# A change to a kernel

A Trainium2 kernel in Tile for eight cores. Each change is traced through the code before it is run; then its result is given, and at the end why.

## The inputs

From the reference program:

~~~python
D_MODEL = 1024
BATCH = 1
SEQ = 256
DEPTH = 2
ATTN_HEAD_DIM = 64
ATTN_HEADS = D_MODEL // 256
ATTN_V_DIM = 2 * ATTN_HEAD_DIM
ATTN_QK_WIDTH = ATTN_HEADS * 2 * ATTN_HEAD_DIM
ATTN_V_WIDTH = ATTN_HEADS * ATTN_V_DIM
Q_BLOCK = 128
ROPE_THETA = 10000.0
SSM_GROUP_CH = 16
SSM_GROUPS = D_MODEL // 32
SSM_WIDTH = SSM_GROUPS * SSM_GROUP_CH
SSM_STATE = 64
SSM_DT_MIN = 1e-3
SSM_DT_MAX = 1e-1
N_BRANCHES = 2
OFF_K = ATTN_QK_WIDTH
OFF_V = OFF_K + ATTN_QK_WIDTH
OFF_U = OFF_V + ATTN_V_WIDTH
OFF_G = OFF_U + SSM_WIDTH
IN_WIDTH = OFF_G + N_BRANCHES * D_MODEL
D_FF = 256 * ((8 * D_MODEL // 3 + 255) // 256)
N_EXPERTS = 8
TOP_K = 2
MOE_BLOCK = 256
RMS_EPS = 1e-6
kernel_name = "hybrid_diffattn_s5_moe_encoder"
~~~

The reference program's inputs, by name, type and shape, before any split over the cores:

~~~text
x: bfloat16 [1, 256, 1024]
norm_mix: bfloat16 [2, 1024]
w_in: bfloat16 [2, 1024, 4096]
attn_lambda: bfloat16 [2, 4, 64]
attn_subln: bfloat16 [2, 128]
ssm_lam_re: bfloat16 [2, 2, 32, 64]
ssm_lam_im: bfloat16 [2, 2, 32, 64]
ssm_log_dt: bfloat16 [2, 2, 32]
ssm_b_re: bfloat16 [2, 2, 32, 64, 16]
ssm_b_im: bfloat16 [2, 2, 32, 64, 16]
ssm_c_re: bfloat16 [2, 2, 32, 16, 64]
ssm_c_im: bfloat16 [2, 2, 32, 16, 64]
ssm_d: bfloat16 [2, 512]
w_glu: bfloat16 [2, 512, 512]
w_branch: bfloat16 [2, 2, 512, 1024]
w_out: bfloat16 [2, 1024, 1024]
norm_ffn: bfloat16 [2, 1024]
ffn_w1: bfloat16 [1, 1024, 2816]
ffn_w3: bfloat16 [1, 1024, 2816]
ffn_w2: bfloat16 [1, 2816, 1024]
moe_router: bfloat16 [1, 1024, 8]
moe_w1: bfloat16 [1, 8, 1024, 2816]
moe_w3: bfloat16 [1, 8, 1024, 2816]
moe_w2: bfloat16 [1, 8, 2816, 1024]
norm_final: bfloat16 [1024]
~~~

## The kernel

This version passes the check below. Parts that the changes do not touch are left out, as marked.

~~~python
import math
from collections import deque
from contextlib import ExitStack
import numpy as np
import ml_dtypes
import concourse.bass as bass
import concourse.tile as tile
from concourse import mybir
BF = mybir.dt.bfloat16
F32 = mybir.dt.float32
ALU = mybir.AluOpType
ACTF = mybir.ActivationFunctionType
AX = mybir.AxisListType
NK = 73
TWO_PI = 6.283185
MAGIC = 12582912.0
EPS = 1e-6
def input_shard_spec():
    ab = ("core_a", "core_b", "hbm")
    return {
        "x": (None, ab, None),
        "ssm_lam_re": (None, None, ab, None),
# ... lines 23 to 28 left out
        "ssm_d": (None, ab),
        "w_branch": (None, None, None, ab),
        "w_out": (None, ab, None),
        "ffn_w1": (None, None, ab),
# ... lines 33 to 38 left out
def _consts():
# ... lines 40 to 65 left out
    cb = np.concatenate([ident, tri, ones], axis=1).astype(ml_dtypes.bfloat16)
    return cf, rope, cb
def kernel(tc, ins, outs):
    nc = tc.nc
    V, A, G, S, P = nc.vector, nc.scalar, nc.gpsimd, nc.sync, nc.tensor
# ... lines 71 to 74 left out
    RG = [list(range(8))]
    W0, W1, W2, W3 = 2, 3, 6, 8
    with ExitStack() as st:
        st.enter_context(tc.manual_schedule())
        cst = st.enter_context(tc.sbuf_pool(name="cst", bufs=1))
        big = st.enter_context(tc.sbuf_pool(name="big", bufs=1))
        ovl = st.enter_context(tc.sbuf_pool(name="ovl", bufs=1))
        wk = st.enter_context(tc.sbuf_pool(name="wk", bufs=1))
        exb = st.enter_context(tc.sbuf_pool(name="exb", bufs=1))
# ... lines 84 to 86 left out
        def mmps(shape, dt=F32, name="mm"):
            return ps.tile(shape, dt, name=name, tag="mm")
        xb = wk.tile([128, 256], BF, name="xb")
        S.dma_start(out=xb[:], in_=ins["x"].rearrange("o j (fq f) -> (o j fq) f", fq=4))
        cf = cst.tile([128, cf_np.shape[1]], F32, name="cf")
        cb = cst.tile([128, 384], BF, name="cb")
        A.preload_act_table(ACTF.Exp)
        onesf = wk.tile([128, 128], F32, name="onesf")
        V.memset(onesf[:], 1.0)
        neghalf = cst.tile([128, 1], F32, name="neghalf")
        V.memset(neghalf[:], -0.5)
        wd = cst.tile([128, 512], BF, name="wd")
# ... lines 99 to 101 left out
        G.affine_select(out=b3, in_=o3, pattern=[[-4, 32], [0, 4]], compare_op=ALU.is_ge, fill=0.0, base=0, channel_multiplier=1)
        G.affine_select(out=b3, in_=b3, pattern=[[4, 32], [0, 4]], compare_op=ALU.is_ge, fill=0.0, base=3, channel_multiplier=-1)
        G.affine_select(out=cb[:, 0:128], in_=onesf[:], pattern=[[-1, 128]], compare_op=ALU.is_equal, fill=0.0, base=0, channel_multiplier=1)
        econ = cst.tile([128, 1], F32, name="econ")
        G.memset(econ[:], math.e)
        def gain(src, name, eng=S):
            t = cst.tile([128, 256], BF, name=name)
            ap = src.rearrange("(fq f) -> fq f", fq=4)
            apb = bass.AP(ap.tensor, ap.offset, [[0, 32], [256, 4], [1, 256]])
            return t, (lambda: eng.dma_start(out=t[:], in_=apb))
        g_mix, g_ffn = [None, None], [None, None]
        g_mix[0], ld_ = gain(ins["norm_mix"][0], "gmix0", S)
        ld_()
        dm = pd.tile([128, 512], F32, name="dm")
        def warm(n_):
            for i_ in range(n_):
                P.matmul(dm[:], wd[:, 0:128], wd[:], start=True, stop=True)
        def smps(shape, dt=F32, name="sm"):
            return pq.tile(shape, dt, name=name, tag="sm")
        raw = []
        def load_raw(l, go, go2):
            pr = wk.tile([8, 128], BF, name=f"pr{l}")
            ld = wk.tile([4, 2], BF, name=f"ld{l}")
            dd = wk.tile([2, 32], BF, name=f"dd{l}")
            bt = wk.tile([128, 2, 4, 16], BF, name=f"bt{l}")
            ct = wk.tile([64, 2, 128], BF, name=f"ct{l}")
            raw.append((pr, ld, dd, bt, ct))
            go(S.dma_start, out=pr[0:4, :], in_=ins["ssm_lam_re"][l].rearrange("d (pair g) p -> (d pair) (g p)", g=2))
            go(S.dma_start, out=pr[4:8, :], in_=ins["ssm_lam_im"][l].rearrange("d (pair g) p -> (d pair) (g p)", g=2))
            go(S.dma_start, out=ld[:], in_=ins["ssm_log_dt"][l].rearrange("d (pair g) -> (d pair) g", g=2))
            for ri, ncn in enumerate(("ssm_c_re", "ssm_c_im")):
                cs = ins[ncn][l].rearrange("d (pair g) h p -> g (d pair) h p", g=2)
                for g in range(2):
                    go2(S.dma_start, out=ct[:, ri, 64 * g:64 * g + 64], in_=cs[g])
            for ri, nb in enumerate(("ssm_b_re", "ssm_b_im")):
                go2(S.dma_start, out=bt[:, ri], in_=ins[nb][l].rearrange("d (pair g) p h -> (g p) (d pair) h", g=2))
            go2(S.dma_start, out=dd[:], in_=ins["ssm_d"][l].rearrange("(pair c) -> pair c", pair=2))
            go2(S.dma_start, out=lamt[l][:], in_=ins["attn_lambda"][l].partition_broadcast(128))
            if l == 0:
                go2(S.dma_start, out=subln[:], in_=ins["attn_subln"].rearrange("l e -> e l"), allow_slow_non_contiguous=True)
        lamt = [cst.tile([128, 4, 64], BF, name=f"lamt{l}") for l in range(2)]
        subln = cst.tile([128, 2], BF, name="subln")
        raw_late = []
        load_raw(0, lambda f, **k: f(**k), lambda f, **k: raw_late.append((f, k)))
        xn_r = [exb.tile([128, 8, 256], BF, name=f"xn_r{i}") for i in range(2)]
        rs_r = [exb.tile([128, 8, 256], BF, name=f"rs_r{i}") for i in range(2)]
        a_r = [exb.tile([128, 8, 128], BF, name="a_r")] * 2
        s_r = [exb.tile([128, 4, 256], BF, name="s_r")] * 2
        h_r = xn_r[1][:].rearrange("p a f -> p (a f)")
        g_r = exb.tile([128, 2], F32, name="g_r")
        o_r = xn_r[0]
        souts = [t[:] for t in (*xn_r, *rs_r, a_r[0], s_r[0], g_r)]
        xn_r = [xn_r[0], xn_r[1], xn_r[0]]
        rs_r = rs_r * 2
        cc = st.enter_context(tc.collective(replica_groups=RG, shared_outs=souts, sems=14))
        sems = list(cc.sems)
        def exchange(dst, src, dst_tile, **pat):
            sem = sems.pop(0)
            inc = cc.remote_dma_broadcast_einops(dst, src, remote_sem=sem, **pat)
            return lambda: cc.wait_inc(sem, inc, acquire=[dst_tile[:]])
        pid = S.partition_id()
        head = pid // 2
        half = pid % 2
        SYNC = mybir.DependencyInfo(mybir.DependencyClass.Sync, mybir.DependencyReason.DATA)
        pending = deque()
        def release(n, marker):
            for _ in range(n):
                if pending:
                    d = pending.popleft()()
                    tc.add_manual_dep(d.ins, marker.ins.name, SYNC, reason="load window")
        def defer(fn, *a, **k):
            pending.append(lambda: fn(*a, **k))
        NC1, NC2 = 256, 256 + 4 * NK + 128
        xcur = wk.tile([128, 256], F32, name="x0", tag="xcur", bufs=2)
        blk = cf[:, 0:128]
        mult = cf[:, NC1:NC1 + 4 * NK].rearrange("p (c k) -> p c k", c=4)
        ey = cf[:, NC2 - 128:NC2].rearrange("p (i c) -> p i c", i=4)
        identf, iota = cf[:, 128:256], cf[:, NC2:NC2 + 256]
        identb, tri, ones = cb[:, 0:128], cb[:, 128:256], cb[:, 256:384]
        rk = cst.tile([128, 2, 128], F32, name="ropek")
        rq = cst.tile([128, 128], F32, name="ropeq")
        def load_win(l, go):
            w = ovl.tile([128, 8, 704], BF, name=f"win{l}", offset=0)
            src = ins["w_in"][l].rearrange("(k p) c -> p k c", p=128)
            go[0](S.dma_start, out=w[:, :, 0:64], in_=src[:, :, bass.ds(1536 + pid * 64, 64)])
            for k in range(2):
                go[1 + k](S.dma_start, out=w[:, 4 * k:4 * k + 4, 64:192], in_=src[:, 4 * k:4 * k + 4, bass.ds(512 + head * 128, 128)])
            if l == 0:
                go[3](S.dma_start, out=rk[:], in_=rope_d[0:256, :].rearrange("(t p) c -> p t c", p=128))
            go[3](S.dma_start, out=w[:, :, 320:448], in_=src[:, :, bass.ds(head * 128, 128)])
            if l == 0:
                go[3](S.dma_start, out=rq[:], in_=rope_d[bass.ds(half * 128 + 256, 128), :])
            go[3](S.dma_start, out=w[:, :, 192:320], in_=src[:, :, bass.ds(1024 + head * 128, 128)])
            go[4](S.dma_start, out=w[:, :, 448:576], in_=src[:, :, bass.ds(2048 + pid * 128, 128)])
            go[5](S.dma_start, out=w[:, :, 576:704], in_=src[:, :, bass.ds(3072 + pid * 128, 128)])
            return w
        def now(f, **k):
            f(**k)
        def u_now(f, **k):
            f(**k)
        def k_now(f, **k):
            f(**k)
            for f_, k_ in raw_late[:8]:
                f_(**k_)
            for f_, k_ in raw_late[8:]:
                raw_defer.append((f_, k_))
        raw_defer = []
        win = [load_win(0, [u_now, k_now, defer, defer, defer, defer]), None]
        def load_mix(l, go):
            def T(shape, name, o):
                return ovl.tile(shape, BF, name=f"{name}{l}", offset=11264 + o)
            wg = T([128, 4, 512], "wg", 0)
            wb0 = T([128, 4, 128], "wb0", 4096)
            wb1 = T([128, 4, 128], "wb1", 5120)
            wo = T([128, 1024], "wo", 6144)
            wgp = ovl.tile([128, 4, 4, 128], BF, name=f"wgp{l}", offset=36864)
            g4 = ins["w_glu"][l].rearrange("(R k x) n -> k R x n", k=4, x=16)
            b4 = ins["w_branch"][l, 1].rearrange("(R k x) n -> k R x n", k=4, x=16)
            for k in range(4):
                go(S.dma_start, out=wg[:, k], in_=g4[k])
            for k in range(4):
                go(S.dma_start, out=wb1[:, k], in_=b4[k])
            go(S.dma_start, out=wb0[:], in_=ins["w_branch"][l, 0].rearrange("(h e) n -> e h n", e=128))
            go(S.dma_start, out=wo[:], in_=ins["w_out"][l])
            def perm():
                for k in range(4):
                    G.tensor_copy(out=wgp[:, :, k].rearrange("p a (R x) -> p a R x", x=16),
                                  in_=wg[:].rearrange("p a (R k x) -> p a k R x", k=4, x=16)[:, :, k])
            return wgp, wb0, wb1, wo, perm
        for f_, k_ in raw_defer:
            defer(f_, **k_)
        mixw = [load_mix(0, defer), None]
        wr = cst.tile([128, 8, 8], F32, name="wr")
        wrb = wk.tile([128, 8, 8], BF, name="wrb")
        f1 = ovl.tile([128, 8, 352], BF, name="f1", offset=19456)
        f3 = ovl.tile([128, 8, 352], BF, name="f3", offset=19456 + 5632)
        f2 = ovl.tile([128, 3, 1024], BF, name="f2", offset=19456 + 11264)
        load_raw(1, defer, defer)
        for i, (nm, l) in enumerate((("norm_ffn", 0), ("norm_mix", 1))):
            t_, ld_ = gain(ins[nm][l], f"g{nm}{l}")
            (g_ffn if i == 0 else g_mix)[l] = t_
            pending.append(ld_)
        defer(S.dma_start, out=f1[:], in_=ins["ffn_w1"][0].rearrange("(k p) f -> p k f", p=128))
        defer(S.dma_start, out=f3[:], in_=ins["ffn_w3"][0].rearrange("(k p) f -> p k f", p=128))
        defer(S.dma_start, out=f2[:, 0:2], in_=ins["ffn_w2"][0, 0:256].rearrange("(k p) d -> p k d", p=128))
        defer(S.dma_start, out=f2[0:96, 2], in_=ins["ffn_w2"][0, 256:352])
        defer(S.dma_start, out=cf[:, NC2:], in_=cf_d[:, NC2:])
        defer(S.dma_start, out=cb[:, 128:384], in_=cb_d[:, 128:384])
        defer(S.dma_start, out=wrb[:], in_=ins["moe_router"][0].rearrange("(k p) e -> p k e", p=128))
        g_ffn[1], ld_ = gain(ins["norm_ffn"][1], "gffn1")
        pending.append(ld_)
        g_fin, ld_ = gain(ins["norm_final"], "gfin")
        pending.append(ld_)
        WINDOWS = dict(mixA0=31, mixB0=5, rs0=2, ag1=8, rs1=5, mixA1=12, mixB1=3, rs2=3)
        def insert(at, fn):
            tail = [pending.popleft() for _ in range(at)]
            rest = list(pending)
            pending.clear()
            pending.extend(tail)
            r = fn()
            pending.extend(rest)
            return r
        m1 = big.tile([128, 11, 8, 256], BF, name="m1", offset=0)
        m3a = big.tile([128, 5, 8, 256], BF, name="m3a", offset=45056)
        m3b = None
        mview = [ins[nm][0, 0].rearrange("(k p) (j c) -> j p k c", p=128, c=256) for nm in ("moe_w1", "moe_w3")]
        def load_m(i, j):
            t = m1[:, j] if i == 0 else (m3a[:, j] if j < 5 else m3b[:, j - 5])
            return S.dma_start(out=t, in_=mview[i][j])
        for j in range(11):
            defer(load_m, 0, j)
            defer(load_m, 1, j)
        def rstd_of(ssum_ps, n, name):
            ms = wk.tile([128, 1], F32, name="ms" + name, tag="ms", bufs=2)
            V.tensor_scalar(out=ms[:], in0=ssum_ps, scalar1=1.0 / n, scalar2=EPS, op0=ALU.mult, op1=ALU.add)
            r = wk.tile([128, 1], F32, name="rs" + name, tag="rstd", bufs=2)
            G.tensor_tensor(out=r[:], in0=ms[:], in1=neghalf[:], op=ALU.pow)
            return r
        def norm_rstd(x, name, hook=lambda i: None, w0=W0, w1=W1):
            sq = wk.tile([128, 256], F32, name="sq" + name, tag="sq", bufs=1)
            ss = wk.tile([128, 1], F32, name="ss" + name, tag="ss", bufs=2)
            A.activation(out=sq[:], in_=x[:], func=ACTF.Square, accum_out=ss[:])
            hook(0)
            warm(w0)
            pt = smps([128, 1], name="pt" + name)
            P.matmul(pt[:], blk, ss[:], start=True, stop=True)
            r = rstd_of(pt[:], 1024.0, name)
            hook(1)
            warm(w1)
            return r
        def norm_ag(x, g, dst, name, hook=lambda i: None, w0=W0, w1=W1, w2=W2):
            r = norm_rstd(x, name, hook, w0, w1)
            xn = wk.tile([128, 256], BF, name="xn" + name, tag="xn", bufs=2)
            V.scalar_tensor_tensor(out=xn[:], in0=x[:], scalar=r[:], in1=g[:], op0=ALU.mult, op1=ALU.mult)
            pt = smps([128, 2, 32, 4], BF, name="tp" + name)
            for dd in range(2):
                P.transpose(pt[:, dd].rearrange("p j q -> p (j q)"), xn[:, dd * 128:(dd + 1) * 128], identb)
            hook(2)
            pay = wk.tile([128, 4, 2, 32], BF, name="pay" + name, tag="pay", bufs=2)
            mk_ = V.tensor_copy(out=pay[:], in_=pt[:].rearrange("p d j q -> p q d j"))
            warm(w2)
            exchange(dst[:], pay[:].rearrange("p a b c -> p (a b c)"), dst, repeat="R p f -> S p R f")()
            return mk_
        def rs_send(psums, scale, dst, name, scale_ap=None):
            part = wk.tile([128, 2, 4, 256], BF, name="part" + name, tag="part")
            for t in range(2):
                for n in range(2):
                    o = part[:, t, 2 * n:2 * n + 2].rearrange("p a b -> p (a b)")
                    sc = scale if scale_ap is None else scale_ap[:, t:t + 1]
                    if n == 0:
                        A.activation(out=o, in_=psums[t][n], func=ACTF.Copy, scale=sc)
                    else:
                        mk_ = V.tensor_scalar(out=o, in0=psums[t][n], scalar1=sc, scalar2=None, op0=ALU.mult)
            exchange(dst[:], part[:].rearrange("p t q f -> p (t q) f"), dst,
                     rearrange="R (S q) tf f -> S (q tf) R f", sizes=dict(q=16))()
            return mk_
        def rs_pre(x, name):
            acc = smps([128, 256], name="acc" + name)
            P.matmul(acc[:], identf, x[:], start=True, stop=False)
            return acc
        def rs_recv(acc, src, name):
            for r in range(8):
                P.matmul(acc[:], identb, src[:, r], start=False, stop=(r == 7))
            xn = wk.tile([128, 256], F32, name="x" + name, tag="xcur", bufs=2)
            V.tensor_copy(out=xn[:], in_=acc[:])
            return xn, acc
        mxst = ExitStack()
        wx = mxst.enter_context(tc.sbuf_pool(name="wx", bufs=1))
        smz = wx.tile([128, 2, 4, 4, 32], BF, name="smz")
        V.memset(smz[:], 0.0)
        caz = ovl.tile([128, 2, 4, 8, 32], BF, name="caz", offset=40960)
        V.memset(caz[:], 0.0)
        eyb = cst.tile([128, 128], BF, name="eyb")
        def bc(ap, shape):
            return ap.broadcast_to(shape)
        lams = [None, None]
        def pexp(o, i, shape):
            G.tensor_tensor(out=o, in0=econ[:].broadcast_to(shape) if len(shape) == 2 else econ[:].unsqueeze(2).broadcast_to(shape), in1=i, op=ALU.pow)
        def lam_prep(l):
            t = wx.tile([128, 2, 64], F32, name=f"lamp{l}", tag="lamp")
            G.tensor_tensor(out=t[:], in0=lamt[l][:, 0:4:2], in1=lamt[l][:, 1:4:2], op=ALU.mult)
            r = wx.tile([128, 2], F32, name=f"lamr{l}", tag="lamr")
            for i in range(2):
                A.activation(out=t[:, i], in_=t[:, i], func=ACTF.Copy, accum_out=r[:, i:i + 1])
            e = wx.tile([128, 2], F32, name=f"lame{l}", tag="lame")
            if l == 0:
                A.activation(out=e[:], in_=r[:], func=ACTF.Exp)
            else:
                pexp(e[:], r[:], [128, 2])
            lams[l] = e
        def lam_fin(l):
            e = lams[l]
            nl = cst.tile([128, 1], F32, name=f"nlam{l}")
            G.tensor_tensor(out=nl[:], in0=e[:, 1:2], in1=e[:, 0:1], op=ALU.subtract)
            G.tensor_scalar(out=nl[:], in0=nl[:], scalar1=-(0.8 - 0.6 * math.exp(-0.3 * l)), scalar2=None, op0=ALU.add)
            lams[l] = nl
        def s5_prep(l, out, wp):
            pr, ld, dd, bt, ct = raw[l]
            n = f"s5_{l}_"
            ldx = wp.tile([4, 2, 64], BF, name=n + "ldx")
# ... lines 362 to 365 left out
            par = wp.tile([128, 12], F32, name=n + "par")
            V.tensor_copy(out=par[:], in_=tp[:, 0:12])
            lre, lim, ldt = par[:, 0:4], par[:, 4:8], par[:, 8:12]
            dt = wp.tile([128, 4], F32, name=n + "dt")
            A.activation(out=dt[:], in_=ldt, func=ACTF.Exp)
            yield
            nn = wp.tile([128, 4], F32, name=n + "nn")
            n2 = wp.tile([128, 4], F32, name=n + "n2")
# ... lines 374 to 378 left out
            rt = wp.tile([128, 2, 4], F32, name=n + "rt")
            V.tensor_tensor(out=rt[:, 0], in0=lre, in1=dt[:], op=ALU.mult)
            V.scalar_tensor_tensor(out=rt[:, 1], in0=lim, scalar=1.0 / (2 * math.pi), in1=dt[:], op0=ALU.mult, op1=ALU.mult)
            mg = wp.tile([128, 4, 9], F32, name=n + "mg")
            V.tensor_tensor(out=mg[:], in0=bc(rt[:, 0].unsqueeze(2), [128, 4, 9]), in1=mult[:, :, 0:9], op=ALU.mult)
            mge = wp.tile([128, 4, 9], F32, name=n + "mge")
# ... lines 385 to 387 left out
            ua = wp.tile([128, 2, 4, NK], F32, name=n + "ua")
            ua_at = wp.last
            V.tensor_tensor(out=ua[:, 1], in0=bc(rt[:, 1].unsqueeze(2), [128, 4, NK]), in1=mult, op=ALU.mult)
            rr = wp.tile([128, 2, 4, NK], F32, name=n + "rr")
# ... lines 392 to 396 left out
            trigs = wp.tile([128, 2, 4, 9], F32, name=n + "trig")
# ... lines 398 to 402 left out
            cT = wp.tile([128, 2, 4, 16], F32, name=n + "cT")
            cv = cps[:].rearrange("p r (c h) -> p r c h", h=16)
            A.activation(out=cT[:], in_=cv, func=ACTF.Copy)
            trigb = wx.tile([128, 2, 4, 64], BF, name=n + "trigb", tag="trigb")
            A.activation(out=trigb[:], in_=rr[:, :, :, 9:73], func=ACTF.Sin, scale=TWO_PI)
            A.preload_act_table(ACTF.Silu if l else ACTF.Exp)
            lrn = wp.tile([128, 2, 4], F32, name=n + "lrn")
# ... lines 410 to 412 left out
            pw = wp.tile([128, 2, 4, 9], F32, name=n + "pw")
            for ri in range(2):
                V.tensor_tensor(out=pw[:, ri], in0=mge[:], in1=trigs[:, ri], op=ALU.mult)
            m2 = wp.tile([128, 4, 4, 8, 16], F32, name=n + "m2")
            def prod(eng, o, a, pwv, k0, nk):
                eng.tensor_tensor(out=o, in0=bc(a.unsqueeze(2), [128, 4, nk, 16]),
                                  in1=bc(pwv[:, :, k0:k0 + nk].unsqueeze(3), [128, 4, nk, 16]), op=ALU.mult)
# ... lines 420 to 422 left out
            ww = wp.tile([128, 2, 4], F32, name=n + "ww")
            t1 = wp.tile([128, 4, 4], F32, name=n + "t1")
# ... lines 425 to 429 left out
            wq = wp.tile([128, 2, 4, 4], F32, name=n + "wq")
            q = wp.tile([128, 4, 4, 4], F32, name=n + "q")
# ... lines 432 to 437 left out
            m = wp.tile([128, 4, 4, 4, 16], F32, name=n + "m", at=ua_at)
            sm = smz
            def comb(eng, ri, i, op):
                for g in range(2):
                    hp = slice(64 * g, 64 * g + 64)
                    eng.tensor_tensor(out=sm[hp, ri, :, :, 16 * g:16 * g + 16], in0=m[hp, i], in1=m[hp, i + 1], op=op)
            prod(G, m[:, 2], bt[:, 0], wq[:, 1], 0, 4)
            prod(G, m[:, 3], bt[:, 1], wq[:, 0], 0, 4)
            dx = wp.tile([2, 4, 32], BF, name=n + "dx")
# ... lines 447 to 451 left out
            rho = wp.tile([128, 2, 4], F32, name=n + "rho")
# ... lines 453 to 459 left out
            sw = wx.tile([128, 2, 4, 128], BF, name=n + "sw", tag="sw")
# ... lines 461 to 470 left out
            dcol = wp.tile([128, 2], F32, name=n + "dcol")
            A.activation(out=dcol[:], in_=tpd[:], func=ACTF.Copy)
            dg = wp.tile([128, 2, 128], BF, name=n + "dg")
            for pair in range(2):
                G.tensor_scalar(out=dg[:, pair], in0=identf, scalar1=dcol[:, pair:pair + 1], scalar2=None, op0=ALU.mult)
            d0 = wx.tile([128, 4, 64], F32, name=n + "d0", tag="d0")
# ... lines 477 to 481 left out
            cac = wp.tile([128, 2, 4, 8, 16], BF, name=n + "cac", at=ua_at)
# ... lines 483 to 506 left out
            tt = wx.tile([128, 2, 4, 32], BF, name=n + "tt", tag="tt")
            A.activation(out=tt[:], in_=fg[:], func=ACTF.Copy)
            out.update(ca=ca, tt=tt)
        class Scratch:
            def __init__(self, base, size):
                self.off, self.end = base, base + size
            def tile(self, shape, dt, name, at=None):
                nb = int(np.prod(shape[1:])) * (2 if dt == BF else 4)
                nb = (nb + 31) // 32 * 32
                if at is None:
                    at = self.off
                    self.off += nb
                    assert self.off <= self.end, (self.off, self.end)
                t = big.tile(shape, dt, name=name, offset=at)
                self.last = at
                return t
        def start_prep(l):
            s5w[l] = {}
            return s5_prep(l, s5w[l], Scratch(45056 + 5 * 4096, 6 * 4096))
        def pump(g, k):
            if g is None:
                return
            for _ in range(k):
                if next(g, 0) == 0:
                    return
        phalf = P.partition_id() % 2
        s5w = [None, None]
        gen0 = start_prep(0)
        def hook0(i):
            if i == 0:
                A.dma_start(out=cf[:, NC1:NC2], in_=cf_d[:, NC1:NC2])
                G.affine_select(out=identf, in_=onesf[:], pattern=[[-1, 128]], compare_op=ALU.is_equal, fill=0.0, base=0, channel_multiplier=1)
            else:
                pump(gen0, 1)
        mk_ag0 = norm_ag(xb, g_mix[0], xn_r[0], "mix0", hook0, 0, 0, 8)
        G.tensor_copy(out=eyb[:].rearrange("p (i c) -> p i c", i=4), in_=ey)
        pump(gen0, 5)
        V.tensor_copy(out=xcur[:], in_=xb[:])
        def mixer(l, x, mk0, gen=None):
            with tc.sbuf_pool(name=f"mx{l}", bufs=1) as wm:
                return mixer_(l, x, wm, mk0, gen)
        def mixer_(l, x, wm, mk0, gen):
            n = f"L{l}_"
            X = xn_r[2 * l]
            w = win[l]
            wg, wb0, wb1, wo = mixw[l][:4]
            sp = s5w[l]
            release(WINDOWS[f"mixA{l}"], mk0)
            def mov(k):
                return X[:, :, k * 32:(k + 1) * 32]
            xk = wk.tile([128, 8, 256], BF, name=n + "xk", tag="part")
            for t in range(2):
# ... lines 559 to 567 left out
            u = wm.tile([128, 2, 64], BF, name=n + "u", tag="u")
# ... lines 569 to 576 left out
            vv = wm.tile([128, 2, 128], BF, name=n + "vv", tag="vv")
            kq = wm.tile([128, 3, 128], BF, name=n + "kq", tag="kq")
            t1 = wm.tile([128, 3, 2, 64], BF, name=n + "rt1", tag="rt1")
            t2 = wm.tile([128, 3, 2, 64], BF, name=n + "rt2", tag="rt2")
            def rope(src, cs, o, nt, hook=None):
                s4 = src.rearrange("p t (c e) -> p t c e", c=2)
                V.tensor_tensor(out=t1[:, o:o + nt], in0=s4, in1=bc(cs[:, :, 0:64].unsqueeze(2), [128, nt, 2, 64]), op=ALU.mult)
                if hook:
                    hook()
                for h in range(2):
                    V.tensor_tensor(out=t2[:, o:o + nt, :, 32 * h:32 * h + 32], in0=s4[:, :, :, 32 - 32 * h:64 - 32 * h],
                                    in1=bc(cs[:, :, 64 + 32 * h:96 + 32 * h].unsqueeze(2), [128, nt, 2, 32]), op=ALU.mult)
                V.tensor_tensor(out=kq[:, o:o + nt], in0=t1[:, o:o + nt].rearrange("p t c e -> p t (c e)"),
                                in1=t2[:, o:o + nt].rearrange("p t c e -> p t (c e)"), op=ALU.add)
            rope(kp[:], rk[:], 0, 2, lambda: pump(gen, 1))
            qp = mmps([128, 128], name=n + "qp")
            for k in range(8):
                P.matmul(qp[:], xk[:, k, bass.ds(phalf * 128, 128)], w[:, k, 320:448], start=(k == 0), stop=(k == 7))
            sps = mmps([128, 2, 2, 2, 64], name=n + "sps")
            for ri in range(2):
                for d in range(2):
                    for pair in range(2):
                        uu = u[:, pair] if d == 0 else u[:, pair, ::-1]
                        P.matmul(sps[:, ri, d, pair], sp["sw"][:, ri, d * 2 + pair], uu, start=True, stop=True)
            rope(qp[:].unsqueeze(1), rq[:].unsqueeze(1), 2, 1)
            tp = smps([128, 3, 128], BF, name=n + "kqT")
            for i in range(3):
                P.transpose(tp[:, i], kq[:, i], identb)
            kqT = wm.tile([128, 3, 128], BF, name=n + "kqTs", tag="kqT")
            A.activation(out=kqT[:], in_=tp[:], func=ACTF.Copy)
            vp = mmps([128, 2, 128], name=n + "vp")
            for t in range(2):
                for k in range(8):
                    P.matmul(vp[:, t], xk[:, k, t * 128:(t + 1) * 128], w[:, k, 192:320], start=(k == 0), stop=(k == 7))
            A.activation(out=vv[:], in_=vp[:], func=ACTF.Copy)
            trigb = sp["trigb"]
            sv = sps[:].rearrange("p r d pair i -> p r (d pair) i")
            zc = wm.tile([128, 2, 4, 64], F32, name=n + "zc", tag="zc")
            zs = wm.tile([128, 2, 4, 64], F32, name=n + "zs", tag="zs")
            zi = wm.tile([128, 2, 4, 64], F32, name=n + "zi", tag="zi")
            V.tensor_tensor(out=zc[:, 0], in0=sv[:, 0], in1=trigb[:, 0], op=ALU.mult)
            V.tensor_tensor(out=zs[:, 1], in0=sv[:, 1], in1=trigb[:, 1], op=ALU.mult)
            G.tensor_tensor(out=zi[:, 0], in0=zc[:, 0], in1=zs[:, 1], op=ALU.add)
            V.tensor_tensor(out=zc[:, 1], in0=sv[:, 1], in1=trigb[:, 0], op=ALU.mult)
            V.tensor_tensor(out=zs[:, 0], in0=sv[:, 0], in1=trigb[:, 1], op=ALU.mult)
            G.tensor_tensor(out=zi[:, 1], in0=zc[:, 1], in1=zs[:, 0], op=ALU.subtract)
            xs = wm.tile([128, 2, 4, 66], BF, name=n + "xs", tag="xs")
            G.memset(xs[:, :, :, 0:1], 0.0)
            pump(gen, 1)
            pt = wm.tile([128, 2, 256], BF, name=n + "p", tag="p")
            mx = wm.tile([128, 2], F32, name=n + "mx", tag="mx")
            den = wm.tile([128, 2], F32, name=n + "den", tag="den")
            scs = []
            for c in range(2):
                sc = mmps([128, 256], name=n + f"sc{c}")
                scs.append(sc)
                cp = slice(64 * c, 64 * c + 64)
                P.matmul(sc[:], kqT[cp, 2], kqT[cp, 0:2].rearrange("p t e -> p (t e)"), start=True, stop=True)
            gp = mmps([128, 2, 256], name=n + "gp")
            def gates(g):
                for k in range(8):
                    P.matmul(gp[:, g], w[:, k, 448 + 128 * g:576 + 128 * g], mov(k), start=(k == 0), stop=(k == 7))
            gates(0)
            for c in range(2):
                V.tensor_reduce(out=mx[:, c:c + 1], in_=scs[c][:], axis=AX.X, op=ALU.max, negate=True)
                A.activation(out=pt[:, c], in_=scs[c][:], func=ACTF.Exp, bias=mx[:, c:c + 1], accum_out=den[:, c:c + 1])
            pump(gen, 1)
            wT = wm.tile([128, 2, 2, 128], BF, name=n + "wT", tag="wT")
            for c in range(2):
                wtp = smps([128, 2, 128], BF, name=n + f"wtp{c}")
                for i in range(2):
                    P.transpose(wtp[:, i], pt[:, c, i * 128:(i + 1) * 128], identb)
                A.activation(out=wT[:, c], in_=wtp[:], func=ACTF.Copy)
            pump(gen, 99)
            A.preload_act_table(ACTF.Gelu)
            op = smps([128, 2, 128], name=n + "op")
            for c in range(2):
                for t in range(2):
                    P.matmul(op[:, c], wT[:, c, t], vv[:, t], start=(t == 0), stop=(t == 1))
            gates(1)
            if l == 0:
                win[1] = insert(4, lambda: load_win(1, [defer] * 6))
            lam_fin(l)
            nlam = lams[l]
            lam_init = 0.8 - 0.6 * math.exp(-0.3 * l)
            sg = cst.tile([128, 1], F32, name=f"sg{l}")
            G.tensor_scalar(out=sg[:], in0=subln[:, l:l + 1], scalar1=1.0 - lam_init, scalar2=None, op0=ALU.mult)
            mixw[l][4]()
            z = wm.tile([128, 2, 4, 64], BF, name=n + "z", tag="z")
            for ri in range(2):
                V.tensor_tensor_scan(out=z[:, ri].rearrange("p c i -> p (c i)"), data0=sp["d0"][:].rearrange("p c i -> p (c i)"),
                                     data1=zi[:, ri].rearrange("p c i -> p (c i)"), initial=0.0, op0=ALU.mult, op1=ALU.add)
            th = wm.tile([128, 2, 256], BF, name=n + "th", tag="th")
            yc = wm.tile([128, 2, 4, 64], BF, name=n + "yc", tag="yc")
            ys = wm.tile([128, 2, 4, 64], BF, name=n + "ys", tag="ys")
            V.tensor_tensor(out=yc[:, 0], in0=z[:, 0], in1=trigb[:, 0], op=ALU.mult)
            V.tensor_tensor(out=ys[:, 1], in0=z[:, 1], in1=trigb[:, 1], op=ALU.mult)
            V.tensor_tensor(out=xs[:, 0, :, 1:65], in0=yc[:, 0], in1=ys[:, 1], op=ALU.subtract)
            V.tensor_tensor(out=yc[:, 1], in0=z[:, 1], in1=trigb[:, 0], op=ALU.mult)
            V.tensor_tensor(out=ys[:, 0], in0=z[:, 0], in1=trigb[:, 1], op=ALU.mult)
            V.tensor_tensor(out=xs[:, 1, :, 1:65], in0=yc[:, 1], in1=ys[:, 0], op=ALU.add)
            pump(gen, 99)
            yp = mmps([64, 4, 64], name=n + "yp")
            for ps_ in range(2):
                for pair in range(2):
                    for i in range(4):
                        o = yp[32 * pair:32 * pair + 32, i]
                        tpz = (0, 32 * pair)
                        if ps_ == 0:
                            P.matmul(o, sp["tt"][:, pair, i], u[:, pair], start=(i == 0), stop=False, tile_position=tpz)
                        P.matmul(o, sp["ca"][:, ps_, pair, 4 + i], xs[:, ps_, pair, 0:64], start=False, stop=False, tile_position=tpz)
                        P.matmul(o, sp["ca"][:, ps_, 2 + pair, 4 + i], xs[:, ps_, 2 + pair, 0:64][:, ::-1], start=False, stop=(ps_ == 1 and i == 3), tile_position=tpz)
            V.reciprocal(out=den[:], in_=den[:])
            cl = wm.tile([128, 1], F32, name=n + "cl", tag="cl")
            V.tensor_tensor(out=cl[:], in0=den[:, 1:2], in1=nlam[:], op=ALU.mult)
            o1 = wm.tile([128, 128], F32, name=n + "o1", tag="o1")
            V.tensor_scalar(out=o1[:], in0=op[:, 1], scalar1=cl[:], scalar2=None, op0=ALU.mult)
            V.scalar_tensor_tensor(out=o1[:], in0=op[:, 0], scalar=den[:, 0:1], in1=o1[:], op0=ALU.mult, op1=ALU.add)
            osq = wm.tile([128, 128], F32, name=n + "osq", tag="osq")
            oss = wm.tile([128, 1], F32, name=n + "oss", tag="oss")
            sb = wm.tile([64, 64, 4], BF, name=n + "sb", tag="sb")
            A.activation(out=sb[:].rearrange("p i k -> p k i"), in_=yp[:], func=ACTF.Gelu)
            A.activation(out=osq[:], in_=o1[:], func=ACTF.Square, accum_out=oss[:])
            r = rstd_of(oss[:], 128.0, n + "a")
            ws = exchange(s_r[l][:], sb[:].rearrange("p i k -> p (i k)"), s_r[l], repeat="R (k x) f -> S (R x) k f", sizes=dict(k=4))
            ab = wm.tile([128, 128], BF, name=n + "ab", tag="ab")
            V.tensor_scalar(out=ab[:], in0=o1[:], scalar1=r[:], scalar2=None, op0=ALU.mult)
            atp = smps([128, 128], BF, name=n + "atp")
            P.transpose(atp[:], ab[:], identb)
            aT = wm.tile([128, 128], BF, name=n + "aT", tag="aT")
            mka = V.tensor_scalar(out=aT[:], in0=atp[:], scalar1=sg[:], scalar2=None, op0=ALU.mult)
            wa = exchange(a_r[l][:], aT[:], a_r[l], repeat="R p f -> S p R f")
            A.activation(out=th[:], in_=gp[:], func=ACTF.Tanh, scale=0.5)
            G.tensor_scalar(out=th[:, 0], in0=th[:, 0], scalar1=2.0, scalar2=2.0, op0=ALU.mult, op1=ALU.add)
            G.tensor_scalar(out=th[:, 1], in0=th[:, 1], scalar1=1.0, scalar2=None, op0=ALU.add)
            warm(3)
            release(WINDOWS[f"mixB{l}"], mka)
            ws()
            tg = wm.tile([128, 4, 256], BF, name=n + "tg", tag="zc")
            s2 = wm.tile([128, 4, 256], BF, name=n + "s2", tag="zs")
            ba = mmps([128, 256], name=n + "ba")
            m01 = wm.tile([128, 2, 256], F32, name=n + "m0", tag="zi")
            m0, m1_ = m01[:, 0], m01[:, 1]
            for k in range(4):
                zp = mmps([128, 256], name=n + f"zp{k}")
                for k2 in range(4):
                    P.matmul(zp[:], wg[:, k2, k], s_r[l][:, k2], start=(k2 == 0), stop=(k2 == 3))
                A.activation(out=tg[:, k], in_=zp[:], func=ACTF.Tanh, scale=0.5)
                V.scalar_tensor_tensor(out=s2[:, k], in0=tg[:, k], scalar=1.0, in1=s_r[l][:, k], op0=ALU.add, op1=ALU.mult)
                if k == 1:
                    wa()
                    for h in range(4):
                        P.matmul(ba[:], wb0[:, h], a_r[l][:, 2 * h:2 * h + 2].rearrange("p a b -> p (a b)"), start=(h == 0), stop=(h == 3))
                if k == 2:
                    V.tensor_tensor(out=m0, in0=th[:, 0], in1=ba[:], op=ALU.mult)
            bs = mmps([128, 256], name=n + "bs")
            for k in range(4):
                P.matmul(bs[:], wb1[:, k], s2[:, k], start=(k == 0), stop=(k == 3))
            V.tensor_tensor(out=m1_, in0=th[:, 1], in1=bs[:], op=ALU.mult)
            mm = wm.tile([128, 256], BF, name=n + "mm", tag="mmg")
            V.tensor_tensor(out=mm[:], in0=m0, in1=m1_, op=ALU.add)
            outp = [[None, None], [None, None]]
            for t in range(2):
                for nn in range(2):
                    o = mmps([128, 512], name=n + f"wo{t}{nn}")
                    P.matmul(o[:], mm[:, t::2], wo[:, nn * 512:(nn + 1) * 512], start=True, stop=True)
                    outp[t][nn] = o[:]
            return rs_send(outp, 0.25, rs_r[2 * l], n + "wo")
        mk_rs0 = mixer(0, xcur, mk_ag0, gen0)
        mixw[1] = insert(5, lambda: load_mix(1, defer))
        release(WINDOWS["rs0"], mk_rs0)
        acc_ = rs_pre(xcur, "L0_mx")
        warm(2)
        gen = start_prep(1)
        pump(gen, 2)
        warm(W3)
        x1, x1p = rs_recv(acc_, rs_r[0], "L0_mx")
        fst = ExitStack()
        fp_ = fst.enter_context(tc.sbuf_pool(name="ffp", bufs=1))
        mk_ag1 = norm_ag(x1p, g_ffn[0], xn_r[1], "ffn0")
        release(WINDOWS["ag1"], mk_ag1)
        pump(gen, 4)
        X = xn_r[1]
        hm = fp_.tile([128, 3, 256], BF, name="hm")
        for f in range(3):
            fw = 128 if f < 2 else 96
            pa = mmps([128, 256], name=f"fa{f}")
            pb = mmps([128, 256], name=f"fb{f}")
            for wt_, pp in ((f1, pa), (f3, pb)):
                for k in range(8):
                    P.matmul(pp[0:fw], wt_[:, k, f * 128:f * 128 + fw], X[:, :, k * 32:(k + 1) * 32], start=(k == 0), stop=(k == 7))
            tb = fp_.tile([128, 256], BF, name=f"ftb{f}", tag="ftb", bufs=2)
            A.activation(out=tb[0:fw], in_=pa[0:fw], func=ACTF.Silu)
            V.tensor_tensor(out=hm[0:fw, f], in0=tb[0:fw], in1=pb[0:fw], op=ALU.mult)
            if f < 2:
                pump(gen, 1)
        outp = [[None, None], [None, None]]
        for t in range(2):
            for nn in range(2):
                o = mmps([128, 512], name=f"f2o{t}{nn}")
                for f in range(3):
                    fw = 128 if f < 2 else 96
                    P.matmul(o[:], hm[0:fw, f, t::2], f2[0:fw, f, nn * 512:(nn + 1) * 512], start=(f == 0), stop=(f == 2))
                outp[t][nn] = o[:]
        mk_rs1 = rs_send(outp, 1.0, rs_r[1], "f2")
        A.preload_act_table(ACTF.Exp)
        release(WINDOWS["rs1"], mk_rs1)
        acc_ = rs_pre(x1, "f2")
        pump(gen, 2)
        warm(W3)
        x2, x2p = rs_recv(acc_, rs_r[1], "f2")
        fst.close()
        mk_ag2 = norm_ag(x2p, g_mix[1], xn_r[2], "mix1")
        pump(gen, 99)
        m3b = big.tile([128, 6, 8, 256], BF, name="m3b", offset=45056 + 5 * 4096)
        mk_rs2 = mixer(1, x2, mk_ag2)
        A.preload_act_table(ACTF.Silu)
        acc_ = rs_pre(x2, "L1_mx")
        warm(W3)
        mxst.close()
        wo_ = st.enter_context(tc.sbuf_pool(name="wo_", bufs=1))
        m2w = ovl.tile([128, 4, 22, 256], BF, name="m2w", offset=0)
        w2v = ins["moe_w2"][0, 0].rearrange("(f p) (dq c) -> dq p f c", p=128, c=256)
        for dq in range(4):
            for f in (0, 11):
                defer(S.dma_start, out=m2w[:, dq, f:f + 11], in_=w2v[dq][:, f:f + 11])
        release(WINDOWS["rs2"], mk_rs2)
        V.tensor_copy(out=wr[:], in_=wrb[:])
        mo = [mmps([128, 2, 256], name=f"mo_{i}") for i in range(3)]
        for t_ in mo:
            V.memset(t_[:], 0.0)
        x3, x3p = rs_recv(acc_, rs_r[2], "L1_mx")
        r = norm_rstd(x3p, "moe")
        hb = wo_.tile([128, 256], BF, name="hb")
        V.scalar_tensor_tensor(out=hb[:], in0=x3p[:], scalar=r[:], in1=g_ffn[1][:], op0=ALU.mult, op1=ALU.mult)
        wh = exchange(xn_r[1][:], hb[:], xn_r[1], repeat="R (q tf) f -> S (R q) tf f", sizes=dict(q=16))
        hf = wo_.tile([128, 256], F32, name="hf")
        V.scalar_tensor_tensor(out=hf[:], in0=x3[:], scalar=r[:], in1=g_ffn[1][:], op0=ALU.mult, op1=ALU.mult)
        hT = wo_.tile([128, 4, 2, 32], F32, name="hT")
        pt = smps([128, 2, 32, 4], F32, name="hTp")
# ... lines 817 to 823 left out
        lgs = wo_.tile([16, 2, 8], F32, name="lgs")
        V.tensor_copy(out=lgs[:], in_=lg[:])
        tops = wo_.tile([16, 2, 8], F32, name="tops")
        for t in range(2):
            V.max(out=tops[:, t], in_=lgs[:, t])
        msum = wo_.tile([16, 2, 1], F32, name="msum")
        V.tensor_tensor(out=msum[:], in0=tops[:, :, 0:1], in1=tops[:, :, 1:2], op=ALU.add)
        ga = wo_.tile([16, 2, 8], F32, name="ga")
        V.scalar_tensor_tensor(out=ga[:], in0=bc(msum[:], [16, 2, 8]), scalar=-0.5, in1=lgs[:], op0=ALU.mult, op1=ALU.add)
        gt = wo_.tile([16, 2, 8], F32, name="gt")
        A.activation(out=gt[:], in_=ga[:], func=ACTF.Tanh)
        gm = wo_.tile([16, 2, 8], F32, name="gm")
        V.tensor_tensor(out=gm[:], in0=lgs[:], in1=bc(tops[:, :, 1:2], [16, 2, 8]), op=ALU.is_ge)
        gg = wo_.tile([16, 2, 8], F32, name="gg")
        mkg = V.scalar_tensor_tensor(out=gg[:], in0=gt[:], scalar=1.0, in1=gm[:], op0=ALU.add, op1=ALU.mult)
        wgt = exchange(g_r[:], gg[:].rearrange("p t e -> p (t e)"), g_r, rearrange="R q (t S) -> S (R q) t", sizes=dict(t=2))
        release(99, mkg)
        wh()
        wgt()
        mk = wo_.tile([128, 2], BF, name="mk")
# ... lines 844 to 850 left out
        mkf = wo_.tile([128, 2], F32, name="mkf")
        V.tensor_scalar(out=mkf[:], in0=g_r[:], scalar1=0.0, scalar2=None, op0=ALU.is_gt)
        cnti = wo_.tile([1, 2], mybir.dt.int32, name="cnti")
        V.tensor_scalar(out=cnti[0:1, 0:1], in0=pp[0:1, 2:3], scalar1=1.0, scalar2=None, op0=ALU.max)
        pos = wo_.tile([128, 3], F32, name="poss")
        V.tensor_copy(out=pos[:], in_=pp[:])
        def load_reg(i, mxv):
            rg = P.shape_register(i)
            P.move_shape([rg], [[(1, P.value_load(cnti[0:1, i:i + 1], min_val=1, max_val=mxv))]])
            return rg
        sel = wo_.tile([128, 2, 256], BF, name="sel")
        for t in range(2):
# ... lines 863 to 866 left out
        xe = wo_.tile([128, 8, 256], BF, name="xe")
# ... lines 868 to 875 left out
        selT = wo_.tile([128, 2, 2, 128], BF, name="selT")
        gs = wo_.tile([128, 2], F32, name="gs")
        he = wo_.tile([128, 22, 256], BF, name="he")
        def wsl(f, k):
            j, h = f // 2, (f % 2) * 128
            a = m1[:, j, k, h:h + 128]
            b = m3a[:, j, k, h:h + 128] if j < 5 else m3b[:, j - 5, k, h:h + 128]
            return a, b
        for f in range(22):
            pa, pb = mo[f % 3][:, 0], mo[f % 3][:, 1]
# ... lines 886 to 888 left out
            tb = wo_.tile([128, 256], BF, name=f"mtb{f}", tag="ftb", bufs=2)
# ... lines 890 to 899 left out
        ye = wo_.tile([128, 2, 1024], BF, name="ye")
        outp = [[None, None], [None, None]]
        def finish_db(db, yt):
            tpp = smps([128, 2, 128], BF, name=f"ytp{db}")
            for c in range(2):
                P.transpose(tpp[:, c], yt[:, c * 128:(c + 1) * 128], identb)
            if db % 2 == 0:
                V.tensor_copy(out=ye[:, :, db * 128:(db + 1) * 128], in_=tpp[:])
            else:
                A.activation(out=ye[:, :, db * 128:(db + 1) * 128], in_=tpp[:], func=ACTF.Copy)
        def combine(nn):
            for t in range(2):
                o = mmps([128, 512], name=f"mo{t}{nn}")
                for c in range(2):
                    om, ym = o[:], ye[:, c, nn * 512:(nn + 1) * 512]
                    if c == 1:
                        om, ym = om.shape_from_register(rc), ym.shape_from_register(rc)
                    P.matmul(om, selT[:, c, t], ym, start=(c == 0), stop=(c == 1))
                outp[t][nn] = o[:]
        prev = None
        for db in range(8):
# ... lines 921 to 923 left out
            yt = wo_.tile([128, 256], BF, name=f"yt{db}", tag="yt", bufs=2)
# ... lines 925 to 940 left out
        ob = wo_.tile([128, 256], BF, name="ob")
        V.scalar_tensor_tensor(out=ob[:], in0=x4p[:], scalar=r[:], in1=g_fin[:], op0=ALU.mult, op1=ALU.mult)
        exchange(o_r[:], ob[:], o_r, repeat="R p f -> S p R f")()
        S.dma_start(out=outs[0].rearrange("o (R j) (fq f) -> (o j fq) R f", R=8, fq=4), in_=o_r[:])
~~~

## The check

Each version is built for the chip and then run in the instruction-level simulator with its race detector on. The run must end, and the outputs must be finite and agree with the reference within bounds. A version can fail by a data race, a semaphore race, a deadlock, NaN or inf, wrong values, a read of memory that it has not written, or a refusal by the build. The simulator fills memory that was never written with NaN and refuses most reads of bytes that still belong to an earlier tile. Tile gives a tile its slot at its first write; tiles of one tag take their slots in the order in which the code first writes them, while other ready work may be reordered; a deadlock over slots is found when the kernel is built. The race detector takes semaphore waits and drains, with what follows from them, as order. Queue order serves between TensorE's matmuls and transposes, except in the row-tile case below; on another engine it does not order a compute instruction's write after an earlier compute instruction's read, whatever the distance. It also counts as data races, when nothing orders them, two engines on one PSUM bank and 32-partition quadrant, reads included; two matmuls from different row tiles of one tiling mode into one bank and quadrant; and two Pool instructions in which different Q7 cores both read or both write the same 16 partitions, the cores being counted from each operand's start partition. A wait on an engine's compute instruction covers its earlier compute instructions. Most reads of SBUF or PSUM bytes last written under another tensor's name are refused, padding included.

## Change 1, to the kernel above

~~~diff
--- before.py
+++ after.py
@@ -227,7 +227,7 @@
                 for k in range(4):
                     G.tensor_copy(out=wgp[:, :, k].rearrange("p a (R x) -> p a R x", x=16),
                                   in_=wg[:].rearrange("p a (R k x) -> p a k R x", k=4, x=16)[:, :, k])
-            return wgp, wb0, wb1, wo, perm
+            return wg, wb0, wb1, wo, perm
         for f_, k_ in raw_defer:
             defer(f_, **k_)
         mixw = [load_mix(0, defer), None]
@@ -661,7 +661,6 @@
             lam_init = 0.8 - 0.6 * math.exp(-0.3 * l)
             sg = cst.tile([128, 1], F32, name=f"sg{l}")
             G.tensor_scalar(out=sg[:], in0=subln[:, l:l + 1], scalar1=1.0 - lam_init, scalar2=None, op0=ALU.mult)
-            mixw[l][4]()
             z = wm.tile([128, 2, 4, 64], BF, name=n + "z", tag="z")
             for ri in range(2):
                 V.tensor_tensor_scan(out=z[:, ri].rearrange("p c i -> p (c i)"), data0=sp["d0"][:].rearrange("p c i -> p (c i)"),
@@ -720,7 +719,7 @@
             for k in range(4):
                 zp = mmps([128, 256], name=n + f"zp{k}")
                 for k2 in range(4):
-                    P.matmul(zp[:], wg[:, k2, k], s_r[l][:, k2], start=(k2 == 0), stop=(k2 == 3))
+                    P.matmul(zp[:], wg[:, k2].rearrange("p (R k x) -> p k R x", k=4, x=16)[:, k], s_r[l][:, k2], start=(k2 == 0), stop=(k2 == 3))
                 A.activation(out=tg[:, k], in_=zp[:], func=ACTF.Tanh, scale=0.5)
                 V.scalar_tensor_tensor(out=s2[:, k], in0=tg[:, k], scalar=1.0, in1=s_r[l][:, k], op0=ALU.add, op1=ALU.mult)
                 if k == 1:
~~~

### Trace

1. The diff, hunk by hunk.
 - `load_mix` returns `wg` in place of `wgp`; the tiles and their eight row loads stay, and `perm` is still returned.
 - `mixw[l][4]()` goes: four `G.tensor_copy` per layer, SBUF to SBUF.
 - The gate matmul's stationary operand becomes a rearranged view of `wg[:, k2]`; `zp` (tag `mm`) and `s_r` are unchanged.

2. Are the same numbers multiplied? The removed copy put `wg[p, a, 64R + 16k + x]` into `wgp[p, a, k, 16R + x]`, with R of 8, k of 4, x of 16. The old operand `wg[:, k2, k]` under the name `wgp` was column m = 16R + x. The new view `"p (R k x) -> p k R x"` indexed `[:, k]` has base 16k and free steps [64, 8], [1, 16].
 - k=0: m=0 reads column 0, m=16 column 64, m=127 column 463.
 - k=1: columns 16 to 31, then 80 to 95, up to 479.
 - k=3: the last column is 448 + 48 + 15 = 511, the end of the 512-wide row.
 These equal the columns the copy fetched, in the same order. Values and bounds match for first, middle and last trips.

3. Do the unpack and indices agree? `wg, wb0, wb1, wo = mixw[l][:4]` binds the raw tile [128, 4, 512]. `wg[:, k2]` is [128, 512], and 512 = 8·4·16 with k=4, x=16 given. The view is [128, 8, 16], hence 128 stationary columns against 128 partitions of `zp`. The contraction is 128 partitions on both operands; `s_r[l][:, k2]` is [128, 256]. The shapes fit.

4. Is a two-level free pattern legal as the stationary operand? Both operands are bf16 in SBUF, with partitions from dim 0 and one row per step. The Trainium skill's SBUF page describes an operand as a start address with step/count pairs in a 4-D layout, later dims being element steps in the partition; steps 64 and 1 stay inside the row, and 64 is far under the 16-bit field. Element alignment holds: starts are multiples of 32 bytes. The TensorE page says a 128-column non-fp32 weight gets fast weight load in four chunks of 32 columns. Each chunk is two R blocks, starting 0, 128, 256, 384 elements into the view, so the chunk step is regular at 128. The page states a limit on a single column step and does not say how a two-level pattern is treated. The shown code has strided stationary operands (`mm[:, t::2]`) and two-level moving ones (`mov(k)`), but no printed two-level stationary one. A builder refusal is therefore a residual risk, not a finding.

5. Who writes `wg` before the read? `go(S.dma_start, out=wg[:, k], in_=g4[k])` for k=0..3 writes all 4·512 columns on 128 partitions, under the name `wg0` or `wg1`. The old reader stood before `release(WINDOWS[f"mixB{l}"], mka)`, the new one after it. The loads were already emitted for an earlier reader, so they still precede this one. Tile now puts the DMA wait on the matmul instead of on the Pool copy.

6. Can `wg1` overwrite `wg0` while it is being read? Both occupy 11264 to 15360. `load_mix(1, defer)` is queued only after `mixer(0, ...)` returns, and its first release follows `mk_rs0`. That marker's data comes from `mm`, which comes from `s2` and all `zp` matmuls. Tile's release of `wg0` now depends on those matmuls, all earlier in program order, so neither a race nor a cycle appears. For layer 1, `m2w` covers 0 to 45056 and is queued after mixer 1, with the same order.

7. Does the unwritten `wgp` matter? It keeps 36864 to 40960 but has no writer and no reader; a tile takes its slot at its first write, so `m2w` meets no holder there. `perm` is never called. No space is added.

8. Did the Pool copies carry an order for something else? Before them is `sg`'s `G.tensor_scalar`, after them `rstd_of`'s pow; all start at partition 0, so Q7 ownership matches. `sg` reaches V through its own dependency. No explicit semaphore was attached to the copies, and Tile derives waits per access. The exchanges of `s_r` and `a_r` keep their `wait_inc` order.

9. PSUM: `zp` groups keep start at k2=0 and stop at k2=3, on the same tag and in the same order. Bank use is unchanged.

10. Weighing: no wrong column, missing writer, overwrite or cycle was found. The riskiest access is the two-level stationary view of `wg`; the step/count encoding and the in-row range to column 511 close it, apart from a possible refusal by the build. The forecast is a pass.

Verdict before the run: it passes the check (chance of passing: 80 in 100).

### Result

The version was refused by the build.

~~~text
AssertionError: matmul: the stationary operand (lhsT) lowers to [[2048, 128], [64, 8], [1, 16]], which must be a [K, M] pattern with exactly one free dimension (got 3 dims including the partition dim); slice or rearrange lhsT so its free dims merge (the compiler back end: "RHS AP can only have one free dimension")
~~~

## Trying a fix

The message shows the gate matmul's `lhsT` as 128 partitions and two free dims, [64, 8] and [1, 16], where one is allowed. They come from `"p (R k x) -> p k R x"` at a fixed `k`: column 64R + 16k + x, 16 adjacent columns, then a jump to the next 64. The change's matmul line set it off, since `wgp` held those 128 columns contiguously. Without the Pool copy, the wanted columns need one common step. Splitting a core's 64 channels as `(x k)` gives column 64R + 4x + k = 4(16R + x) + k, which `wg[:, k2, k::4]` expresses. The row splits of `w_glu` and `w_branch` and the `s_r` exchange must follow, so that contraction rows and the product with `s_r` agree. The dead `wgp` and `perm` go.

~~~diff
--- before.py
+++ after.py
@@ -215,7 +215,6 @@
             wb1 = T([128, 4, 128], "wb1", 5120)
             wo = T([128, 1024], "wo", 6144)
-            wgp = ovl.tile([128, 4, 4, 128], BF, name=f"wgp{l}", offset=36864)
-            g4 = ins["w_glu"][l].rearrange("(R k x) n -> k R x n", k=4, x=16)
-            b4 = ins["w_branch"][l, 1].rearrange("(R k x) n -> k R x n", k=4, x=16)
+            g4 = ins["w_glu"][l].rearrange("(R x k) n -> k R x n", k=4, x=16)
+            b4 = ins["w_branch"][l, 1].rearrange("(R x k) n -> k R x n", k=4, x=16)
             for k in range(4):
                 go(S.dma_start, out=wg[:, k], in_=g4[k])
@@ -224,9 +223,5 @@
             go(S.dma_start, out=wb0[:], in_=ins["w_branch"][l, 0].rearrange("(h e) n -> e h n", e=128))
             go(S.dma_start, out=wo[:], in_=ins["w_out"][l])
-            def perm():
-                for k in range(4):
-                    G.tensor_copy(out=wgp[:, :, k].rearrange("p a (R x) -> p a R x", x=16),
-                                  in_=wg[:].rearrange("p a (R k x) -> p a k R x", k=4, x=16)[:, :, k])
-            return wg, wb0, wb1, wo, perm
+            return wg, wb0, wb1, wo
         for f_, k_ in raw_defer:
             defer(f_, **k_)
@@ -698,5 +693,5 @@
             A.activation(out=osq[:], in_=o1[:], func=ACTF.Square, accum_out=oss[:])
             r = rstd_of(oss[:], 128.0, n + "a")
-            ws = exchange(s_r[l][:], sb[:].rearrange("p i k -> p (i k)"), s_r[l], repeat="R (k x) f -> S (R x) k f", sizes=dict(k=4))
+            ws = exchange(s_r[l][:], sb[:].rearrange("p i k -> p (i k)"), s_r[l], repeat="R (x k) f -> S (R x) k f", sizes=dict(k=4))
             ab = wm.tile([128, 128], BF, name=n + "ab", tag="ab")
             V.tensor_scalar(out=ab[:], in0=o1[:], scalar1=r[:], scalar2=None, op0=ALU.mult)
@@ -720,5 +715,5 @@
                 zp = mmps([128, 256], name=n + f"zp{k}")
                 for k2 in range(4):
-                    P.matmul(zp[:], wg[:, k2].rearrange("p (R k x) -> p k R x", k=4, x=16)[:, k], s_r[l][:, k2], start=(k2 == 0), stop=(k2 == 3))
+                    P.matmul(zp[:], wg[:, k2, k::4], s_r[l][:, k2], start=(k2 == 0), stop=(k2 == 3))
                 A.activation(out=tg[:, k], in_=zp[:], func=ACTF.Tanh, scale=0.5)
                 V.scalar_tensor_tensor(out=s2[:, k], in0=tg[:, k], scalar=1.0, in1=s_r[l][:, k], op0=ALU.add, op1=ALU.mult)
~~~

The operand becomes one free dim, step 4 and count 128, ending at column 511 for k = 3. Rows of `wg`, `wb1`, `s_r` and `s2` all become channel 64R + 4x + k, so the values agree up to summation order. Eight row loads per layer and every window count stay. The new risk is the exchange's source split, but `wh` already sends `"R (q tf) f -> S (R q) tf f"`, the same form. A pass is likely. Chance of passing: 88 in 100.

The patched version passed the check.

The run confirms the patched lines together: the build accepts `wg[:, k2, k::4]`, and the outputs agree with the reference with the new channel order in loads and exchange; it was not run on a chip. The patch cures the fault. The Pool copies stay out and nothing of the change is given up. Dropping `wgp` and `perm` was not tested alone and is not shown to be needed.

## Why change 1 failed

The rule comes from the build's message: in a matmul like this one, without `perf_mode=DoubleRow`, lhsT must have exactly one free dimension once mergeable dims are merged. Two free dims merge only if the outer step equals the inner step times the inner count; here that product is 1·16, and R steps by 64. Before the change, `perm` packed the columns into `wgp`, so that `wgp[:, k2, k]` was 128 contiguous elements.

On a chip. The build refuses this version, so no program exists and nothing reaches a chip.

The trace in hindsight. Step 4 went wrong. It did reach the place, asked whether a two-level stationary pattern is legal, and noted "no printed two-level stationary one"; then it left a "residual risk, not a finding". It relied on the general 4-D operand layout of the SBUF page, which says what an operand can encode, not what the builder takes for lhsT. Its regular chunk step of 128 answered a different question. Step 3 had already passed over the fault: it counted the [128, 8, 16] view as 128 stationary columns and concluded that the shapes fit, without asking whether the dims 8 and 16 merge into one M.

The printed code gave a hint: four Pool copies per layer existed only to make `wgp[:, k2, k]` contiguous, while the moving operand `mov(k)` was used with two free levels directly. That asymmetry suggests a limit on the stationary side, though the rule itself comes from the message.

Step 10 repeated the error by letting encoding and in-row range close the access. The refusal does not contradict the column arithmetic of step 2 or the ordering in steps 5 to 9. The patched version's pass fits the ordering argument, since its gate matmuls also read `wg` directly; it does not test step 2, because it uses another channel order.

To carry over. When a change feeds a rearranged view straight to a matmul without `perf_mode=DoubleRow` as lhsT, lower it to step/count pairs and check that its free dims merge into one; a packing copy being removed may have existed for exactly that.
